# A change to a kernel

A Trainium2 kernel in Tile for eight cores. Each change is traced through the code before it is run; then its result is given, and at the end why.

## The inputs

From the reference program:

~~~python
D_MODEL = 1024
BATCH = 1
SEQ = 1024
DEPTH = 1
N_MIXERS = 2
FNET_GROUPS = 8
FNET_GROUP_DIM = D_MODEL // FNET_GROUPS
DIFF_HEADS = 8
DK = D_MODEL // (2 * DIFF_HEADS)
DV = 2 * DK
QK_WIDTH = DIFF_HEADS * 2 * DK
V_WIDTH = DIFF_HEADS * DV
Q_BLOCK = 128
ALIBI_MAX_BIAS = 8.0
D_FF = 2816
CONV_WIDTH = 3
LN_EPS = 1e-5
ALPHA = (2.0 * DEPTH) ** 0.25
BETA = (8.0 * DEPTH) ** -0.25
kernel_name = "hybrid_fnet_diffattn_encoder"
_drawn_inputs = setup_float32
def setup_float32(seed: int = 0) -> dict:
    key = jax.random.key(0)
    keys = iter(jax.random.split(key, 64))
    def nrm(shape, scale):
        return jax.random.normal(next(keys), shape, jnp.float32) * scale
    def gain(n):
        return 1.0 + nrm((n,), 0.02)
    d = {}
    d["x"] = nrm((BATCH, SEQ, D_MODEL), 1.0)
    d["c"] = nrm((BATCH, D_MODEL), 1.0)
    def ada(prefix):
        d[prefix + "ada_w"] = nrm((D_MODEL, 6 * D_MODEL), 0.5 * D_MODEL ** -0.5)
        d[prefix + "ada_b"] = nrm((6 * D_MODEL,), 0.01)
    def ln(name):
        d[name + "_g"] = gain(D_MODEL)
        d[name + "_b"] = nrm((D_MODEL,), 0.01)
    def ffn(prefix):
        d[prefix + "ffn_w_up"] = nrm((D_MODEL, 2 * D_FF), BETA * D_MODEL ** -0.5)
        d[prefix + "ffn_conv_w"] = nrm((CONV_WIDTH, 2 * D_FF), CONV_WIDTH ** -0.5)
        d[prefix + "ffn_conv_b"] = nrm((2 * D_FF,), 0.01)
        d[prefix + "ffn_w_down"] = nrm((D_FF, D_MODEL), BETA * D_FF ** -0.5)
    ada("l0_")
    d["l0_fnet_w_out"] = nrm((D_MODEL, D_MODEL), BETA * D_MODEL ** -0.5)
    ln("l0_ln_mix")
    ffn("l0_")
    ln("l0_ln_ffn")
    ada("l1_")
    w_qk = nrm((D_MODEL, 2 * QK_WIDTH), D_MODEL ** -0.5)
    w_v = nrm((D_MODEL, V_WIDTH), BETA * D_MODEL ** -0.5)
    d["l1_attn_w_in"] = jnp.concatenate([w_qk, w_v], axis=1)
    d["l1_attn_lambda_q1"] = nrm((DK,), 0.1)
    d["l1_attn_lambda_k1"] = nrm((DK,), 0.1)
    d["l1_attn_lambda_q2"] = nrm((DK,), 0.1)
    d["l1_attn_lambda_k2"] = nrm((DK,), 0.1)
    d["l1_attn_subln_g"] = gain(DV)
    d["l1_attn_w_out"] = nrm((V_WIDTH, D_MODEL), BETA * V_WIDTH ** -0.5)
    ln("l1_ln_mix")
    ffn("l1_")
    ln("l1_ln_ffn")
    return d
def setup_float32(seed=0):
    import zlib
    import numpy as np
    out = dict(_drawn_inputs(seed))
    spreads = {}
    factors = {'l0_ada_b': 8.0,
     'l0_ln_mix_g': 7.338,
     'l0_ln_mix_b': 14.852,
     'l0_ffn_conv_b': 64.0,
     'l0_ln_ffn_g': 8.004,
     'l0_ln_ffn_b': 16.336,
     'l0_ffn_w_up': 3.813,
     'l0_ffn_conv_w': 3.782,
     'l0_ffn_w_down': 3.751}
    for name, (base, spread) in spreads.items():
        noise = np.random.default_rng([zlib.crc32(name.encode()), seed]).standard_normal(out[name].shape)
        drawn = base * np.exp(spread * noise) if base else spread * noise
        out[name] = __import__('jax').numpy.asarray(drawn.astype(out[name].dtype))
    for name, factor in factors.items():
        out[name] = (out[name] * factor).astype(out[name].dtype)
    return out
def setup_inputs():
    return {k: jnp.asarray(v).astype(jnp.bfloat16) for k, v in setup_float32(0).items()}
~~~

## The kernel

This version passes the check below.

~~~python
import math
import numpy as np
import ml_dtypes
import concourse.bass as bass
from concourse import mybir
from concourse.libnrt import (
    TRN2_NUM_CORES_PER_NODE,
    PhysicalAddress,
    get_dma_mask_from_physical,
    logical_to_physical_core_id,
)
BF = mybir.dt.bfloat16
F32 = mybir.dt.float32
AF = mybir.ActivationFunctionType
OP = mybir.AluOpType
MESH = ("core_a", "core_b", "hbm")
G8 = [list(range(8))]
D = 1024
FF = 2816
FS = FF // 8
CH = [(0, 128), (128, 128)]
EPS = 1e-5
ALPHA = 2.0 ** 0.25
def input_shard_spec():
    return {"x": (None, MESH, None), "l0_ada_b": (None,)}
def _tables():
    s = np.arange(256)[:, None]
    m = np.arange(128)[None, :]
    ang = lambda k: 2 * np.pi * ((s * k) % 1024) / 1024
    blocks = []
    for r in (1, 3, 0, 2):
        c, sn = np.cos(ang(4 * m + r)), np.sin(ang(4 * m + r))
        if r == 0:
            sn[:, 0] = np.cos(ang(np.array([[512]])))[:, 0]
        blocks += [c, sn]
    seq = np.stack(blocks, axis=1).reshape(2, 128, 8, 128).transpose(1, 0, 2, 3)
    d = np.arange(128)
    a2 = 2 * np.pi * ((d[:, None] * d[None, :]) % 128) / 128
    norm = 1.0 / math.sqrt(1024 * 128)
    ch = np.concatenate([np.cos(a2) * norm, -np.sin(a2) * norm, np.sin(a2) * norm, np.eye(128)], axis=1)
    bf = ml_dtypes.bfloat16
    return np.ascontiguousarray(seq).astype(bf), ch.astype(bf)
def kernel(tc, ins, outs):
    nc = tc.nc
    seq_np, ch_np = _tables()
    seq_d = nc.inline_tensor(seq_np, name="dft_seq")
    ch_d = nc.inline_tensor(ch_np, name="dft_ch")
    NOSYNC = mybir.DependencyInfo(mybir.DependencyClass.NoSync, mybir.DependencyReason.DATA)
    SYNC = mybir.DependencyInfo(mybir.DependencyClass.Sync, mybir.DependencyReason.DATA)
    ET = mybir.EngineType
    with tc.sbuf_pool(name="sb", bufs=1) as p, tc.psum_pool(name="ps", bufs=1) as pp:
        T = lambda shape, dt, name, tag=None: p.tile(shape, dt, name=name, tag=tag or name)
        P = lambda shape, bank, name, dt=F32: pp.tile(shape, dt, name=name, tag=name, offset=bank * 2048)
        last = [None]
        after = [None]
        def load(out, in_):
            i = nc.sync.dma_start(out=out, in_=in_).ins
            if last[0] is not None:
                tc.add_manual_dep(i, last[0].name, NOSYNC, reason="load order")
            if after[0] is not None:
                tc.add_manual_dep(i, after[0].name, SYNC, reason="load start")
                after[0] = None
            last[0] = i
            return i
        hx = T([128, 8, 128], BF, "hx")
        fr = T([128, 8, 128], BF, "fr")
        ma = [T([128, 8, 3], F32, f"ma{i}") for i in range(2)]
        hall = [[T([128, 8, n, 64], BF, f"hall{a}{j}") for j, n in enumerate((2, 2, 4))] for a in range(2)]
        gr = [T([128, 8, 128], BF, f"gr{t}") for t in range(2)] + [T([128, 6, 128], BF, "gr2")]
        al = T([128, 4, 8, 256], BF, "al")
        def main(cc):
            sems = iter(cc.sems)
            def send(out, src, pattern, kind, **sizes):
                s = next(sems)
                inc = cc.remote_dma_broadcast_einops(out, src, remote_sem=s, **{kind: pattern}, sizes=sizes or None)
                return lambda: cc.wait_inc(s, inc, acquire=[out])
            A2A = ("R p S f -> S p R f", "rearrange")
            AG = ("R p f -> S p R f", "repeat")
            x = T([128, D], BF, "x")
            for h in range(2):
                nc.scalar.dma_start(out=x[:, h * 512:(h + 1) * 512], in_=ins["x"][0, :, h * 512:(h + 1) * 512])
            c8 = T([8, 128], BF, "c8")
            nc.scalar.dma_start(out=c8[:], in_=ins["c"][0].rearrange("(k p) -> k p", p=128))
            chm = T([128, 512], BF, "chm")
            nc.scalar.dma_start(out=chm[:], in_=ch_d[:, :])
            cd, ident = chm[:, 0:128], chm[:, 384:512]
            seq = T([128, 2, 8, 128], BF, "seq")
            eps_t = T([128, 2], F32, "eps_t")
            nc.vector.memset(eps_t[:, 0:1], EPS)
            nc.vector.memset(eps_t[:, 1:2], EPS / (ALPHA * ALPHA))
            warm = T([128, 2], F32, "warm")
            nc.scalar.activation(out=warm[:, 0:1], in_=eps_t[:, 0:1], func=AF.Sqrt)
            pid = nc.sync.partition_id()
            vpid = nc.vector.partition_id()
            ada = ins["l0_ada_w"].rearrange("(k p) n -> p k n", p=128)
            adb = ins["l0_ada_b"]
            aw = {}
            ab = [T([128, 3], BF, f"ab{i}") for i in range(2)]
            def load_ada(i, between=None):
                aw[i] = T([128, 8, 384], BF, f"aw{i}", tag="aw")
                for h in range(2):
                    if h and between:
                        load_gm(between)
                    load(aw[i][:, 4 * h:4 * h + 4], ada[:, 4 * h:4 * h + 4, bass.ds(pid * 384 + i * 3072, 384)])
                load(ab[i][:], adb[bass.ds(pid * 384 + i * 3072, 384)].rearrange("(q p) -> p q", p=128))
            load_ada(0)
            load(seq[:, :, 0:2], seq_d[:, :, 0:2])
            dz = T([128, 512], BF, "dz")
            nc.vector.memset(dz[:], 0.0)
            def spin(n, bank, rhs=None):
                if n == 0:
                    return
                t = P([128, 512], bank, f"spin{len(spins)}")
                spins.append(t)
                for _ in range(n):
                    nc.tensor.matmul(t[:], dz[:, 0:128], dz[:] if rhs is None else rhs, start=True, stop=True)
            spins = []
            spin(11, 7)
            st = T([128, 2, 6], F32, "st0")
            for h in range(2):
                nc.vector.bn_stats(out=st[:, h, :], in_=x[:, h * 512:(h + 1) * 512])
            mv0 = T([128, 2], F32, "mv0")
            rs0 = T([128, 1], F32, "rs0")
            nc.vector.bn_aggr(out=mv0[:], in_=st[:])
            nc.scalar.activation(out=rs0[:], in_=mv0[:, 1:2], func=AF.Sqrt, bias=eps_t[:, 0:1])
            nc.vector.reciprocal(out=rs0[:], in_=rs0[:])
            hn = T([128, D], BF, "hn")
            hn_i = nc.vector.tensor_scalar(out=hn[:], in0=x[:], scalar1=mv0[:, 0:1], scalar2=rs0[:], op0=OP.subtract, op1=OP.mult).ins
            wait_hx = send(hx[:], hn[:].rearrange("p (s f) -> p s f", s=8), *A2A)
            s8 = T([8, 128], BF, "s8")
            nc.scalar.activation(out=s8[:], in_=c8[:], func=AF.Silu)
            cps = P([128, 8], 6, "cps", BF)
            nc.tensor.transpose(cps[:], s8[:], chm[0:8, 384:392])
            cs = T([128, 8], BF, "cs")
            nc.scalar.copy(out=cs[:], in_=cps[:])
            nc.scalar.activation(out=warm[:, 0:1], in_=eps_t[:, 0:1], func=AF.Sqrt)
            rotf = T([128, 256], F32, "rotf")
            nc.scalar.copy(out=rotf[:, 0:128], in_=ident)
            nc.scalar.copy(out=rotf[:, 128:256], in_=ident)
            rot = lambda lanes: rotf[:, lanes:lanes + 128]
            after[0] = hn_i
            load(seq[:, :, 2:4], seq_d[:, :, 2:4])
            load(seq[:, :, 4:8], seq_d[:, :, 4:8])
            wo = T([128, 8, D], BF, "wo")
            wod = ins["l0_fnet_w_out"].rearrange("(g p) n -> p g n", p=128)
            def load_wo(*parts):
                for g, h0, *h1 in parts:
                    c = slice(512 * h0, 512 * (h1[0] if h1 else h0 + 1))
                    load(wo[:, g, c], wod[:, g, c])
            load_wo((0, 0, 2), (1, 0))
            def ada_matmuls(i, bank):
                mps = P([128, 3], bank, f"mps{i}")
                for q in range(3):
                    for k in range(8):
                        nc.tensor.matmul(mps[:, q:q + 1], aw[i][:, k, q * 128:(q + 1) * 128], cs[:, k:k + 1], start=(k == 0), stop=(i == 0 and k == 7))
                    if i:
                        nc.tensor.matmul(mps[:, q:q + 1], ident, ab[i][:, q:q + 1], start=False, stop=True)
                return mps
            def ada_vectors(i, mps):
                mo = T([128, 3], F32, f"mo{i}")
                if i:
                    mo_i = nc.scalar.copy(out=mo[:], in_=mps[:]).ins
                else:
                    mo_i = nc.vector.tensor_tensor(out=mo[:], in0=mps[:], in1=ab[i][:], op=OP.add).ins
                return ma[i][:].rearrange("p r q -> p (r q)"), send(ma[i][:], mo[:], *AG), mo_i
            mps = ada_matmuls(0, 7)
            spin(2, 6)
            wait_hx()
            he = T([128, 4, 128], BF, "he")
            ho = T([128, 4, 128], BF, "ho")
            nb = T([128, 2, 128], BF, "nb")
            hee = T([128, 2, 128], BF, "hee")
            heo = T([128, 2, 128], BF, "heo")
            nc.vector.tensor_tensor(out=ho[:], in0=hx[:, 0:4], in1=hx[:, 4:8], op=OP.subtract)
            nc.vector.tensor_tensor(out=nb[:], in0=hx[:, 6:8], in1=hx[:, 2:4], op=OP.subtract)
            ma1, wait_ma1, mo_i = ada_vectors(0, mps)
            after[0] = mo_i
            load_wo((1, 1), (2, 0, 2), (3, 0, 2), (4, 0, 2), (5, 0))
            nc.vector.tensor_tensor(out=he[:], in0=hx[:, 0:4], in1=hx[:, 4:8], op=OP.add)
            nc.vector.tensor_tensor(out=hee[:], in0=he[:, 0:2], in1=he[:, 2:4], op=OP.add)
            nc.vector.tensor_tensor(out=heo[:], in0=he[:, 0:2], in1=he[:, 2:4], op=OP.subtract)
            a_, b_ = ho[:, 0:2], ho[:, 2:4]
            Pt = T([128, 514], BF, "Pt")
            Qt = T([128, 514], BF, "Qt")
            nc.gpsimd.memset(Qt[:, 0:514:512], 0.0)
            C1, S1, C3, S3, C0, S0, C2, S2 = range(8)
            plans = [
                ("po", 0, [[(a_, C1), (nb, S1)], [(a_, C3), (b_, S3)]]),
                ("qo", 1, [[(a_, S1), (b_, C1)], [(a_, S3), (nb, C3)]]),
                ("ee", 2, [[(hee, C0)], [(hee, S0)]]),
                ("eo", 3, [[(heo, C2)], [(heo, S2)]]),
            ]
            sc1 = T([128, 1], F32, "sc1")
            shv = T([128, 1], BF, "shv")
            chs = T([128, 384], BF, "chs")
            for nm, bank, groups in plans:
                ps = P([128, 2, 128], bank, nm)
                for q, terms in enumerate(groups):
                    mm = [(src, tb, i) for src, tb in terms for i in range(2)]
                    for n, (src, tb, i) in enumerate(mm):
                        nc.tensor.matmul(ps[:, q, :], src[:, i, :], seq[:, i, tb, :], start=(n == 0), stop=(n == len(mm) - 1))
                t4 = lambda t: t[:, 0:512].rearrange("p (m q) -> p q m", q=4)
                if nm == "po":
                    nc.scalar.copy(out=t4(Pt)[:, 1::2, :], in_=ps[:])
                elif nm == "qo":
                    nc.vector.tensor_copy(out=t4(Qt)[:, 1::2, :], in_=ps[:])
                elif nm == "ee":
                    nc.vector.tensor_copy(out=Pt[:, 0:512:4], in_=ps[:, 0, :])
                    nc.vector.tensor_copy(out=Pt[:, 512:513], in_=ps[:, 1, 0:1])
                    nc.vector.tensor_copy(out=Qt[:, 4:512:4], in_=ps[:, 1, 1:128])
                else:
                    nc.scalar.copy(out=Pt[:, 2:512:4], in_=ps[:, 0, :])
                    nc.scalar.copy(out=Qt[:, 2:512:4], in_=ps[:, 1, :])
            wait_ma1()
            nc.vector.tensor_scalar(out=sc1[:], in0=ma1[:, bass.ds(vpid + 8, 1)], scalar1=1.0, scalar2=None, op0=OP.add)
            nc.vector.tensor_scalar(out=shv[:], in0=ma1[:, bass.ds(vpid, 1)], scalar1=1024.0, scalar2=None, op0=OP.mult)
            nc.vector.tensor_scalar(out=chs[:], in0=chm[:, 0:384], scalar1=sc1[:], scalar2=None, op0=OP.mult)
            fT = T([128, D], BF, "fT")
            fq = [P([128, 256], bank, f"fq{j}") for j, bank in enumerate((4, 6, 5, 7))]
            cols = (slice(0, 256), slice(256, 512), slice(512, 256, -1), slice(256, 0, -1))
            for j, sl in enumerate(cols):
                nc.tensor.matmul(fq[j][:], chs[:, 0:128], Pt[:, sl], start=True, stop=False)
                if j == 0:
                    nc.tensor.matmul(fq[0][:, 0:1], cd, shv[:], start=False, stop=False)
            for j, sl in enumerate(cols):
                nc.tensor.matmul(fq[j][:], chs[:, 128:256] if j < 2 else chs[:, 256:384], Qt[:, sl], start=False, stop=True)
            for j in range(4):
                o = fT[:, 256 * j:256 * j + 256]
                if j % 2:
                    nc.scalar.copy(out=o, in_=fq[j][:])
                else:
                    ft_i = nc.vector.tensor_copy(out=o, in_=fq[j][:]).ins
            wait_fr = send(fr[:], fT[:].rearrange("p (s f) -> p s f", s=8), *A2A)
            def gate_columns(i, col):
                gc = T([128, 8], BF, f"gc{i}")
                nc.vector.tensor_scalar(out=gc[:], in0=col, scalar1=1.0 / ALPHA, scalar2=None, op0=OP.mult)
                return gc
            def gate_rows(i, gc, bank, parts):
                w, l = D // parts, 128 // parts
                ps = P([128, w], bank, f"gps{i}")
                for c in range(w // 128):
                    for h in range(parts):
                        k = h * (w // 128) + c
                        nc.tensor.matmul(ps[h * l:(h + 1) * l, c * 128:(c + 1) * 128], gc[:, k:k + 1].to_broadcast([128, l]), ident, start=True, stop=True)
                return ps
            gps = gate_rows(0, gate_columns(0, ma1[:, 16:24]), 6, 2)
            g1b = T([128, 512], BF, "g1b")
            nc.scalar.copy(out=g1b[:], in_=gps[:])
            spin(5, 0)
            xh = T([128, 2, 512], BF, "xh")
            gm = {nm: T([128, w], BF, nm) for nm, w in (("mix_g", 512), ("mix_b", 512), ("ffn_g", 256), ("ffn_b", 256))}
            def load_gm(nm):
                w = gm[nm].shape[1]
                l = w // 8
                load(gm[nm][:], ins["l0_ln_" + nm].rearrange("(h w) -> h w", w=w)[:, None, :].to_broadcast([D // w, l, w]))
            after[0] = ft_i
            load_wo((5, 1), (6, 0, 2), (7, 0, 2))
            for h in range(2):
                load(xh[h * 64:h * 64 + 64], ins["x"][0].rearrange("(a q) d -> q a d", q=64)[:, :, h * 512:(h + 1) * 512])
            load_ada(1, "mix_g")
            load_gm("mix_b")
            cv = T([4, 2, FS], BF, "cv")
            load(cv[0:3], ins["l0_ffn_conv_w"].rearrange("w (h f) -> w h f", h=2)[:, :, bass.ds(pid * FS, FS)])
            load(cv[3:4], ins["l0_ffn_conv_b"][None, :].rearrange("w (h f) -> w h f", h=2)[:, :, bass.ds(pid * FS, FS)])
            wu = T([128, 8, 2, FS], BF, "wu")
            wud = ins["l0_ffn_w_up"].rearrange("(k p) (h n) -> p k h n", p=128, h=2)
            KO = [0, 4, 1, 5, 2, 6, 3, 7]
            def load_wu(ks):
                for k in ks:
                    load(wu[:, k], wud[:, k, :, bass.ds(pid * FS, FS)])
            load_wu(KO[:3])
            same = T([128, 128], F32, "same")
            lane = T([128, 4, 6], F32, "lane")
            nc.vector.tensor_tensor(out=same[:], in0=rot(0), in1=rot(32), op=OP.add)
            nc.vector.tensor_tensor(out=same[:], in0=same[:], in1=rot(64), op=OP.add)
            nc.vector.tensor_tensor(out=same[:], in0=same[:], in1=rot(96), op=OP.add)
            nc.vector.memset(lane[:], 0.0)
            for j in range(4):
                nc.vector.memset(lane[32 * j:32 * j + 32, j, :], 1.0)
            wait_fr()
            yp = [P([128, 512], 4 + a, f"yp{a}") for a in range(2)]
            for a, gs in ((0, range(7)), (1, range(2)), (0, (7,)), (1, range(2, 8))):
                for g in gs:
                    for h in range(2):
                        nc.tensor.matmul(yp[a][h * 64:h * 64 + 64, :], fr[:, g, a * 64:a * 64 + 64], wo[:, g, h * 512:(h + 1) * 512], start=(g == 0), stop=(g == 7))
            ma2 = None
            sc2 = T([128, 8], F32, "sc2")
            cwf = T([128, 7, 4], F32, "cwf")
            h2 = [T([128, 8, 64], BF, f"h2{a}") for a in range(2)]
            x1 = [T([128, 512], BF, f"x1{a}") for a in range(2)]
            wait_h = [[None] * 3, [None] * 3]
            h2_i = [None, None]
            def front(a):
                bank = (6, 5)[a]
                tile = lambda nm, w=512, dt=BF: T([128, w], dt, f"{nm}a{a}")
                y, z, m, xn = (tile("res_" + c) for c in "yzmn")
                def means(nm, src, which):
                    s6, mv, rs = (tile(nm + c, w, F32) for c, w in (("s6", 6), ("mv", 2), ("rs", 1)))
                    sp = P([128, 2, 6], bank, f"{nm}sp{a}")
                    nc.vector.bn_stats(out=s6[:], in_=src)
                    yield
                    for h in range(2):
                        nc.tensor.matmul(sp[:, h, :], rot(64 * h), s6[:], start=True, stop=True)
                    yield
                    nc.vector.bn_aggr(out=mv[:], in_=sp[:])
                    nc.scalar.activation(out=rs[:], in_=mv[:, 1:2], func=AF.Sqrt, bias=eps_t[:, which:which + 1])
                    yield mv[:, 0:1], rs[:]
                if a:
                    yc = tile("res_c")
                    nc.scalar.copy(out=yc[:], in_=yp[a][:])
                    yield "c"
                    nc.vector.tensor_tensor(out=y[:], in0=yc[:], in1=g1b[:], op=OP.mult)
                else:
                    nc.vector.tensor_tensor(out=y[:], in0=yp[a][:], in1=g1b[:], op=OP.mult)
                yield "y"
                (nc.gpsimd if a else nc.vector).tensor_tensor(out=z[:], in0=y[:], in1=xh[:, a, :], op=OP.add)
                yield "z"
                for l, mr in zip("bsa", means("mz", z[:], 1)):
                    yield l
                mu, rs = mr
                nc.vector.scalar_tensor_tensor(out=m[:], in0=z[:], scalar=mu, in1=gm["mix_g"][:], op0=OP.subtract, op1=OP.mult)
                yield "m"
                nc.vector.reciprocal(out=rs, in_=rs)
                yield "r"
                nc.vector.scalar_tensor_tensor(out=x1[a][:], in0=m[:], scalar=rs, in1=gm["mix_b"][:], op0=OP.mult, op1=OP.add)
                yield "x"
                for l, mr in zip("BSA", means("mx", x1[a][:], 0)):
                    yield l
                mu, rs = mr
                nc.vector.reciprocal(out=rs, in_=rs)
                nc.vector.tensor_scalar(out=xn[:], in0=x1[a][:], scalar1=mu, scalar2=rs, op0=OP.subtract, op1=OP.mult)
                yield "N"
                tp = [P([128, 2, 128], (7, 3 + 2 * a)[e], f"tp{a}{e}", BF) for e in range(2)]
                for c in range(4):
                    nc.tensor.transpose(tp[c % 2][:, c // 2, :], xn[:, c * 128:(c + 1) * 128], ident)
                yield "T"
                for c in range(4):
                    for h in range(2):
                        k = c + 4 * h
                        src, dst = tp[c % 2][:, c // 2, h * 64:h * 64 + 64], h2[a][:, 2 * c + h, :]
                        if c % 2:
                            i = nc.scalar.activation(out=dst, in_=src, func=AF.Identity, scale=sc2[:, k:k + 1], bias=ma2[:, k:k + 1])
                        else:
                            i = nc.vector.tensor_scalar(out=dst, in0=src, scalar1=sc2[:, k:k + 1], scalar2=ma2[:, k:k + 1], op0=OP.mult, op1=OP.add)
                h2_i[a] = i.ins
                for j, (c, n) in enumerate(((0, 2), (2, 2), (4, 4))):
                    wait_h[a][j] = send(hall[a][j][:].rearrange("p r c q -> p r (c q)"), h2[a][:, c:c + n].rearrange("p c q -> p (c q)"), *AG)
                yield "H"
            def h_rows(a, k):
                c, h = k % 4, k // 4
                return hall[a][min(c, 2)][:, :, h + (2 if c == 3 else 0), :]
            us = {}
            x1p = [P([128, 2, 256], bank, f"x1p{a}") for a, bank in ((0, 6), (1, 4))]
            def quarter_rows(a):
                for b in range(2):
                    for j in range(4):
                        lane0 = 64 * (j // 2) + 32 * b
                        nc.tensor.matmul(x1p[a][32 * j:32 * j + 32, b, :], ident[:, lane0:lane0 + 32], x1[a][:, (j % 2) * 256:(j % 2) * 256 + 256], start=True, stop=True)
            def conv_columns():
                cwp = P([128, 7, 4], 4, "cwp", BF)
                for hf in range(2):
                    for c in range(2):
                        nc.tensor.transpose(cwp[:, hf * 3 + c, :], cv[:, hf, c * 128:c * 128 + 128], chm[0:4, 384:388])
                    for b in range(2):
                        nc.tensor.transpose(cwp[64 * b:64 * b + 64, hf * 3 + 2, :], cv[:, hf, 256:320], chm[0:4, 384:388])
                        l = 64 * (1 - hf) + 32 * b
                        nc.tensor.transpose(cwp[l:l + 32, 6, :], cv[:, hf, 320:352], chm[0:4, 384:388])
                return cwp
            edge = [T([128, 2, 10], BF, f"edge{i}") for i in range(3)]
            for e in edge:
                nc.vector.memset(e[:], 0.0)
            BLOCKS = {(0, 1): [(0, 8, 0)], (0, 0): [(0, 8, 2)], (1, 1): [(0, 4, 0), (4, 4, 1)], (1, 0): [(0, 4, 2), (4, 2, 3), (6, 2, 7)]}
            def open_up(t):
                for hf in (1, 0):
                    us[t, hf] = [P([128, n, 2, 64], bank, f"u{t}{hf}{r}") for r, n, bank in BLOCKS[t, hf]]
            def up(t, hf, part, r0, n, a, k):
                o = CH[t][0]
                b0 = r0 - BLOCKS[t, hf][part][0]
                nc.tensor.matmul(us[t, hf][part][:, b0:b0 + n, a, :], wu[:, k, hf, o:o + 128], h_rows(a, k)[:, r0:r0 + n], start=(a == 0 and k == 0), stop=(a == 1 and k == 7))
            FIRST = [(k, hf) for k in KO for hf in (1, 0)]
            def up_first(steps):
                for k, hf in steps:
                    for h in range(2):
                        up(0, hf, 0, 4 * h, 4, 0, k)
            ups = 0
            fronts = [front(0), front(1)]
            for word in ("0yzb 1c 1y 0s spin3 1z 0am ada1 mo1 0r 0x 0B spin4 0S 1b 1s spin2 0A 1a 0N 0T spin5 mod2 0H 1m gate2 copies 1r 1x 1B up up 1S up up up 1A 1N up up 1T 1H quarters").split():
                if word == "ada1":
                    mps = ada_matmuls(1, 1)
                elif word == "mo1":
                    ma2, wait_ma2, mo1_i = ada_vectors(1, mps)
                    after[0] = mo1_i
                    load_wu(KO[3:])
                elif word == "mod2":
                    wait_ma2()
                    nc.vector.tensor_scalar(out=sc2[:], in0=ma2[:, 8:16], scalar1=1.0, scalar2=None, op0=OP.add)
                    gc2 = gate_columns(1, ma2[:, 16:24])
                elif word == "gate2":
                    gps = gate_rows(1, gc2, 6, 4)
                    cwp = conv_columns()
                elif word == "copies":
                    g2b = T([128, 256], BF, "g2b")
                    nc.scalar.copy(out=g2b[:], in_=gps[:])
                    nc.scalar.copy(out=cwf[:], in_=cwp[:])
                elif word == "quarters":
                    quarter_rows(1)
                    quarter_rows(0)
                elif word == "up":
                    if not us:
                        open_up(0)
                        wait_h[0][0]()
                    elif ups in (4, 8):
                        wait_h[0][ups // 4]()
                    up_first(FIRST[ups:ups + 1])
                    ups += 1
                elif word[:4] == "spin":
                    spin(int(word[4:]), 0)
                else:
                    for l in word[1:]:
                        assert next(fronts[int(word[0])]) == l
            tc.keep_in_program_order(nc.gpsimd.memset(al[:], 0.0))
            nc.scalar.activation(out=warm[:, 1:2], in_=eps_t[:, 0:1], func=AF.Gelu)
            after[0] = h2_i[1]
            wd = T([128, 2, 8, D], BF, "wd")
            wd2 = T([128, 6, D], BF, "wd2")
            wds = ins["l0_ffn_w_down"].rearrange("(r f) n -> f r n", r=8)
            for t, (o, n) in enumerate(CH[:2]):
                for r in range(0, 8, 2):
                    load(wd[:, t, r:r + 2], wds[o:o + n, r:r + 2])
            wdr = ins["l0_ffn_w_down"].rearrange("(r g f) n -> r f g n", r=8, f=16)
            for r in range(8):
                load(wd2[16 * r:16 * r + 16], wdr[r][:, 16:22])
            load_gm("ffn_g")
            load_gm("ffn_b")
            x1q = T([128, 2, 2, 256], BF, "x1q")
            wait_g = {}
            up_first(FIRST[ups:8])
            wait_h[0][2]()
            up_first(FIRST[8:])
            for hf in (1, 0):
                for j, ks in enumerate((KO[:2], KO[2:4], KO[4:])):
                    if hf:
                        wait_h[1][j]()
                    for k in ks:
                        for h in range(2):
                            up(0, hf, 0, 4 * h, 4, 1, k)
            for a in range(2):
                nc.vector.tensor_copy(out=x1q[:, a], in_=x1p[a][:])
            A2A_G = "R (i f) S q -> S (R f) i q", "rearrange"
            f_, v_, gl_, ga_ = {}, {}, {}, {}
            def conv(t, hf):
                us_ = [u[:].rearrange("p r a q -> p (r a q)") for u in us[t, hf]]
                ff = T([128, D], F32, f"f{t}{hf}", tag=f"f{hf}" if t == 0 else f"f1{hf}")
                vv = v_[t, hf] = T([128, D], BF, f"v{t}{hf}", tag=f"v{t}{hf}")
                w = lambda i: cwf[:, hf * 3 + t, i:i + 1]
                def stt(out, u, i, add):
                    nc.vector.scalar_tensor_tensor(out=out, in0=u, scalar=w(i), in1=add, op0=OP.mult, op1=OP.add)
                c0 = 0
                for h, u in enumerate(us_):
                    m = u.shape[1]
                    c1 = c0 + m
                    nc.scalar.activation(out=ff[:, c0:c1], in_=u, func=AF.Identity, scale=w(1), bias=w(3))
                    yield
                    stt(ff[:, c0 + 1:c1], u[:, 0:m - 1], 0, ff[:, c0 + 1:c1])
                    if h:
                        before = us_[h - 1]
                        stt(ff[:, c0:c0 + 1], before[:, before.shape[1] - 1:], 0, ff[:, c0:c0 + 1])
                        stt(vv[:, c0 - 1:c0], u[:, 0:1], 2, ff[:, c0 - 1:c0])
                    stt(vv[:, c0:c1 - 1], u[:, 1:m], 2, ff[:, c0:c1 - 1])
                    c0 = c1
                    yield
                nc.vector.tensor_copy(out=vv[:, D - 1:D], in_=ff[:, D - 1:D])
                yield
            half = lambda nm, tag, dt=BF: T([128, D], dt, nm, tag=tag)[:, 0:512].rearrange("p (r q) -> p r q", q=64)
            ALL = slice(0, 8)
            uz, uy1, uy0 = (P([128, 8, 64], 4 + i, "u" + nm) for i, nm in enumerate(("z", "y1", "y0")))
            es01, es2 = P([128, 2, 2, 8], 7, "es01"), P([128, 2, 8], 3, "es2")
            es = [es01[:, 0], es01[:, 1], es2[:]]
            def up_rest(u, hf, a, l, o, n, k):
                nc.tensor.matmul(u[l:l + n], wu[:, k, hf, o:o + n], h_rows(a, k), start=(k == 0), stop=(k == 7))
            def edge_conv(x, u, ci, swap, nm, f, vtag):
                w = lambda i: cwf[:, ci, i:i + 1]
                e = edge[x]
                ef = e[:].rearrange("p a b -> p (a b)")
                nc.scalar.copy(out=e[:, :, 0:8], in_=u[:, :, 0:64:63].rearrange("p r q -> p q r"))
                nc.scalar.activation(out=f, in_=u[:], func=AF.Identity, scale=w(1), bias=w(3))
                yield
                for l in range(0, 128, swap):
                    a = (l // swap) % 2
                    src = l + swap - 2 * swap * a
                    mv = ef[:, a:a + 18].rearrange("p (x y) -> p x y", y=9)[:, :, 0:8]
                    nc.tensor.matmul(es[x][l:l + swap], ident[:, src:src + swap], mv, start=True, stop=True)
                yield
                v = half("v" + nm, vtag)
                stt = lambda out, u, i, add: nc.vector.scalar_tensor_tensor(out=out, in0=u, scalar=w(i), in1=add, op0=OP.mult, op1=OP.add)
                stt(f[:, :, 1:64], u[:, :, 0:63], 0, f[:, :, 1:64])
                yield v
                stt(f[:, :, 0], es[x][:, 1], 0, f[:, :, 0])
                stt(v[:, :, 0:63], u[:, :, 1:64], 2, f[:, :, 0:63])
                stt(v[:, :, 63], es[x][:, 0], 2, f[:, :, 63])
                yield
            for hf in (1, 0):
                for _ in conv(0, hf):
                    pass
            for k in KO:
                for hf in range(2):
                    for a in range(2):
                        up_rest(uz, hf, a, 64 * (1 - hf) + 32 * a, 320, 32, k)
            fzy = T([128, D], F32, "fzy0", tag="f1")[:].rearrange("p (x r q) -> p x r q", x=2, q=64)
            cz = edge_conv(0, uz, 6, 32, "z", fzy[:, 0], "v11")
            cy1 = edge_conv(1, uy1, 5, 64, "y1", half("fy1", "f0", F32), "v10")
            cy0 = edge_conv(2, uy0, 2, 64, "y0", fzy[:, 1], "v01")
            def up_y(u, hf):
                for k in KO:
                    for a in range(2):
                        up_rest(u, hf, a, 64 * a, 256, 64, k)
            next(cz)
            up_y(uy1, 1)
            next(cz)
            vz = next(cz)
            next(cz)
            gl0 = T([128, D], BF, "glu0", tag="gl0")
            ga0 = T([128, D], BF, "ga0")
            nc.scalar.activation(out=gl0[:], in_=v_[0, 1][:], func=AF.Gelu)
            nc.gpsimd.tensor_tensor(out=ga0[:], in0=gl0[:], in1=v_[0, 0][:], op=OP.mult)
            wait_g[0] = send(gr[0][:], ga0[:].rearrange("p (s f) -> p s f", s=8), *A2A)
            next(cy1)
            up_y(uy0, 0)
            next(cy1)
            vy1 = next(cy1)
            next(cy1)
            next(cy0)
            glz, gly = half("glz", "gl1"), half("gly", "gl0")
            nc.scalar.activation(out=glz[64:128], in_=vz[0:64], func=AF.Gelu)
            nc.scalar.activation(out=gly, in_=vy1, func=AF.Gelu)
            open_up(1)
            def up_one(hf, part, ks):
                r0, n, _ = BLOCKS[1, hf][part]
                for k in ks:
                    for a in range(2):
                        up(1, hf, part, r0, n, a, k)
            up_one(1, 0, KO[:4])
            next(cy0)
            vy0 = next(cy0)
            next(cy0)
            up_one(1, 0, KO[4:])
            up_one(1, 1, KO)
            for part in range(3):
                up_one(0, part, KO)
            c11 = conv(1, 1)
            next(c11)
            gaz = T([128, 8, 64], BF, "gaz")
            gay = T([128, 8, 64], BF, "gay")
            nc.gpsimd.tensor_tensor(out=gaz[64:128], in0=glz[64:128], in1=vz[64:128], op=OP.mult)
            nc.gpsimd.tensor_tensor(out=gay[:], in0=gly, in1=vy0, op=OP.mult)
            wait_z = [send(gr[2][:, 4:6, 64 * a:64 * a + 64], gaz[64 + 32 * a:96 + 32 * a], *A2A_G, f=16) for a in range(2)]
            wait_z += [send(gr[2][:, 0:4, 64 * a:64 * a + 64], gay[64 * a:64 * a + 64], *A2A_G, f=16) for a in range(2)]
            wait_g[2] = lambda: [w() for w in wait_z]
            c10 = conv(1, 0)
            next(c11)
            next(c11)
            next(c10)
            for _ in c11:
                pass
            gl1 = T([128, D], BF, "glu1", tag="gl1")
            ga1 = T([128, D], BF, "ga1")
            nc.scalar.activation(out=gl1[:], in_=v_[1, 1][:], func=AF.Gelu)
            next(c10)
            next(c10)
            nc.gpsimd.tensor_tensor(out=ga1[:, 0:510], in0=gl1[:, 0:510], in1=v_[1, 0][:, 0:510], op=OP.mult)
            next(c10)
            next(c10)
            nc.vector.tensor_tensor(out=ga1[:, 510:766], in0=gl1[:, 510:766], in1=v_[1, 0][:, 510:766], op=OP.mult)
            next(c10)
            next(c10)
            nc.vector.tensor_tensor(out=ga1[:, 766:D], in0=gl1[:, 766:D], in1=v_[1, 0][:, 766:D], op=OP.mult)
            wait_g[1] = send(gr[1][:], ga1[:].rearrange("p (s f) -> p s f", s=8), *A2A)
            nc.scalar.activation(out=warm[:, 0:1], in_=eps_t[:, 0:1], func=AF.Sqrt)
            y2 = [P([128, 256], 4 + i, f"y2{i}") for i in range(4)]
            def down(i, t):
                for r in range(8 if t < 2 else 6):
                    w = wd[:, t, r] if t < 2 else wd2[:, r]
                    for j in range(4):
                        nc.tensor.matmul(y2[i][32 * j:32 * j + 32, :], gr[t][:, r, 32 * i:32 * i + 32], w[:, 256 * j:256 * j + 256], start=(t == 0 and r == 0), stop=(t == 1 and r == 7))
            fin = T([128, 4, 256], BF, "fin")
            def back_chain(i):
                t = f"b{i}"
                y, z, m = (T([128, 256], BF, f"res_{c}b{i}") for c in "yzm")
                s6, s24 = T([128, 6], F32, "s6" + t), T([128, 4, 6], F32, "s24" + t)
                sp = P([128, 4, 6], i, "sp" + t)
                mv, rs = T([128, 2], F32, "mv" + t), T([128, 1], F32, "rs" + t)
                flat = lambda x: x[:].rearrange("p a b -> p (a b)")
                nc.vector.tensor_tensor(out=y[:], in0=y2[i][:], in1=g2b[:], op=OP.mult)
                yield
                nc.vector.tensor_tensor(out=z[:], in0=y[:], in1=x1q[:, i // 2, i % 2], op=OP.add)
                yield
                nc.vector.bn_stats(out=s6[:], in_=z[:])
                yield
                nc.vector.tensor_tensor(out=s24[:], in0=s6[:, None, :].to_broadcast([128, 4, 6]), in1=lane[:], op=OP.mult)
                yield
                nc.tensor.matmul(flat(sp), same[:], flat(s24), start=True, stop=True)
                yield
                nc.vector.bn_aggr(out=mv[:], in_=sp[:])
                nc.scalar.activation(out=rs[:], in_=mv[:, 1:2], func=AF.Sqrt, bias=eps_t[:, 1:2])
                yield
                nc.vector.scalar_tensor_tensor(out=m[:], in0=z[:], scalar=mv[:, 0:1], in1=gm["ffn_g"][:], op0=OP.subtract, op1=OP.mult)
                yield
                nc.vector.reciprocal(out=rs[:], in_=rs[:])
                yield
                nc.vector.scalar_tensor_tensor(out=fin[:, i], in0=m[:], scalar=rs[:], in1=gm["ffn_b"][:], op0=OP.mult, op1=OP.add)
                yield
            back = [back_chain(i) for i in range(4)]
            wait_g[0]()
            wait_g[2]()
            for i in range(2):
                down(i, 0)
                down(i, 2)
            down(2, 0)
            wait_g[1]()
            for piece in ((0, 1), (1, 1), (2, 2), "00000", (2, 1), "1101011", (3, 0), (3, 2), (3, 1), "002121121223232323323333"):
                if isinstance(piece, tuple):
                    down(*piece)
                else:
                    for i in piece:
                        next(back[int(i)], None)
            return fin
        shared = [hx, fr, *ma, *hall[0], *hall[1], *gr]
        with tc.manual_schedule(engines={ET.PE, ET.DVE, ET.Activation}):
            with tc.collective(replica_groups=G8, shared_outs=[s[:] for s in shared], sems=16) as cc:
                fin = main(cc)
        NODE = TRN2_NUM_CORES_PER_NODE
        with tc.collective(replica_groups=G8, shared_outs=[al[:]], sems=4) as cc:
            for i in range(4):
                for arm in tc.SwitchCoreId([ET.Pool], n=4 * NODE):
                    rank = arm.logical % 8
                    base = arm.logical % NODE - rank
                    phys = [logical_to_physical_core_id(base + r, arm.node_id_4, trn_type="TRN2") for r in range(8)]
                    assert phys[rank] == arm.pa.phys
                    mask = [get_dma_mask_from_physical(q, phys[0]) for q in phys]
                    pa = PhysicalAddress.from_phys(phys[0])
                    cc.remote_dma(al[:, i, rank, :], fin[:, i, :], remote_sem=cc.sems[i], pid=pa.pnc, routing_id=pa.rid, dma_engine_mask=mask[rank])
                    if not rank:
                        cc.wait_inc(cc.sems[i], sum(bin(m).count("1") for m in mask), acquire=[al[:, i]])
        ov = outs[0][0].rearrange("(r i q) (j c) -> i j q r c", i=4, q=32, j=4)
        for i in range(4):
            for j in range(4):
                lanes = slice(32 * j, 32 * j + 32)
                nc.sync.dma_start(out=ov[i][j], in_=al[lanes, i])
~~~

## The check

Each version is built for the chip and then run in the instruction-level simulator with its race detector on. The run must end, and the outputs must be finite and agree with the reference within bounds. A version can fail by a data race, a semaphore race, a deadlock, NaN or inf, wrong values, a read of memory that it has not written, or a refusal by the build. The simulator fills memory that was never written with NaN and refuses most reads of bytes that still belong to an earlier tile. Tile gives a tile its slot at its first write; tiles of one tag take their slots in the order in which the code first writes them, while other ready work may be reordered; a deadlock over slots is found when the kernel is built. The race detector takes semaphore waits and drains, with what follows from them, as order. Queue order serves between TensorE's matmuls and transposes, except in the row-tile case below; on another engine it does not order a compute instruction's write after an earlier compute instruction's read, whatever the distance. It also counts as data races, when nothing orders them, two engines on one PSUM bank and 32-partition quadrant, reads included; two matmuls from different row tiles of one tiling mode into one bank and quadrant; and two Pool instructions in which different Q7 cores both read or both write the same 16 partitions, the cores being counted from each operand's start partition. A wait on an engine's compute instruction covers its earlier compute instructions. Most reads of SBUF or PSUM bytes last written under another tensor's name are refused, padding included.

## Change 1, to the kernel above

~~~diff
--- before.py
+++ after.py
@@ -369,7 +369,7 @@
             edge = [T([128, 2, 10], BF, f"edge{i}") for i in range(3)]
             for e in edge:
                 nc.vector.memset(e[:], 0.0)
-            BLOCKS = {(0, 1): [(0, 8, 0)], (0, 0): [(0, 8, 2)], (1, 1): [(0, 4, 0), (4, 4, 1)], (1, 0): [(0, 4, 2), (4, 2, 3), (6, 2, 7)]}
+            BLOCKS = {(0, 1): [(0, 8, 0)], (0, 0): [(0, 8, 2)], (1, 1): [(0, 4, 0), (4, 4, 1)], (1, 0): [(0, 2, 2), (2, 2, 3), (4, 2, 7), (6, 2, 6)]}
             def open_up(t):
                 for hf in (1, 0):
                     us[t, hf] = [P([128, n, 2, 64], bank, f"u{t}{hf}{r}") for r, n, bank in BLOCKS[t, hf]]
@@ -384,7 +384,7 @@
                         up(0, hf, 0, 4 * h, 4, 0, k)
             ups = 0
             fronts = [front(0), front(1)]
-            for word in ("0yzb 1c 1y 0s spin3 1z 0am ada1 mo1 0r 0x 0B spin4 0S 1b 1s spin2 0A 1a 0N 0T spin5 mod2 0H 1m gate2 copies 1r 1x 1B up up 1S up up up 1A 1N up up 1T 1H quarters").split():
+            for word in ("0yzb 1c 1y 0s spin4 1z 0am ada1 mo1 0r 0x 0B conv spin2 0S 1b 1s spin2 0A 1a 0N 0T spin5 mod2 0H 1m gate2 spin3 1r 1x 1B up up up 1S up up up 1A 1N 1T up up 1H quarters").split():
                 if word == "ada1":
                     mps = ada_matmuls(1, 1)
                 elif word == "mo1":
@@ -397,11 +397,10 @@
                     gc2 = gate_columns(1, ma2[:, 16:24])
                 elif word == "gate2":
                     gps = gate_rows(1, gc2, 6, 4)
-                    cwp = conv_columns()
-                elif word == "copies":
                     g2b = T([128, 256], BF, "g2b")
                     nc.scalar.copy(out=g2b[:], in_=gps[:])
-                    nc.scalar.copy(out=cwf[:], in_=cwp[:])
+                elif word == "conv":
+                    nc.scalar.copy(out=cwf[:], in_=conv_columns()[:])
                 elif word == "quarters":
                     quarter_rows(1)
                     quarter_rows(0)
@@ -545,7 +544,7 @@
             next(cy0)
             up_one(1, 0, KO[4:])
             up_one(1, 1, KO)
-            for part in range(3):
+            for part in range(4):
                 up_one(0, part, KO)
             c11 = conv(1, 1)
             next(c11)
@@ -562,6 +561,8 @@
             next(c10)
             for _ in c11:
                 pass
+            next(c10)
+            next(c10)
             gl1 = T([128, D], BF, "glu1", tag="gl1")
             ga1 = T([128, D], BF, "ga1")
             nc.scalar.activation(out=gl1[:], in_=v_[1, 1][:], func=AF.Gelu)
@@ -570,15 +571,15 @@
             nc.gpsimd.tensor_tensor(out=ga1[:, 0:510], in0=gl1[:, 0:510], in1=v_[1, 0][:, 0:510], op=OP.mult)
             next(c10)
             next(c10)
-            nc.vector.tensor_tensor(out=ga1[:, 510:766], in0=gl1[:, 510:766], in1=v_[1, 0][:, 510:766], op=OP.mult)
-            next(c10)
-            next(c10)
+            nc.gpsimd.tensor_tensor(out=ga1[:, 510:766], in0=gl1[:, 510:766], in1=v_[1, 0][:, 510:766], op=OP.mult)
+            for _ in c10:
+                pass
             nc.vector.tensor_tensor(out=ga1[:, 766:D], in0=gl1[:, 766:D], in1=v_[1, 0][:, 766:D], op=OP.mult)
             wait_g[1] = send(gr[1][:], ga1[:].rearrange("p (s f) -> p s f", s=8), *A2A)
             nc.scalar.activation(out=warm[:, 0:1], in_=eps_t[:, 0:1], func=AF.Sqrt)
             y2 = [P([128, 256], 4 + i, f"y2{i}") for i in range(4)]
-            def down(i, t):
-                for r in range(8 if t < 2 else 6):
+            def down(i, t, *rows):
+                for r in range(*rows or (8 if t < 2 else 6,)):
                     w = wd[:, t, r] if t < 2 else wd2[:, r]
                     for j in range(4):
                         nc.tensor.matmul(y2[i][32 * j:32 * j + 32, :], gr[t][:, r, 32 * i:32 * i + 32], w[:, 256 * j:256 * j + 256], start=(t == 0 and r == 0), stop=(t == 1 and r == 7))
@@ -617,7 +618,7 @@
                 down(i, 2)
             down(2, 0)
             wait_g[1]()
-            for piece in ((0, 1), (1, 1), (2, 2), "00000", (2, 1), "1101011", (3, 0), (3, 2), (3, 1), "002121121223232323323333"):
+            for piece in ((0, 1), (1, 1), (2, 2), "00000", (2, 1), "1101011", (3, 0), (3, 2), "0021211221", (3, 1, 0, 4), "2", (3, 1, 4, 8), "222333323333"):
                 if isinstance(piece, tuple):
                     down(*piece)
                 else:
~~~

### Trace

1. The hunks in order.
 - `BLOCKS[1, 0]` becomes four two-row parts in banks 2, 3, 7, 6 (formerly 4+2+2 rows in 2, 3, 7). New PSUM tile `u103` in bank 6.
 - The word list: spin counts change, `conv` is new after `0B`, `spin3` comes after `gate2`, there are eight `up` words for seven, and `1T` moves ahead of two `up`s.
 - `gate2` now holds the `g2b` copy. `conv` holds the transposes into bank 4 and the `cwf` copy.
 - `range(3)` becomes `range(4)` over parts.
 - Two `next(c10)` come before `gl1`. `ga1[:, 510:766]` moves to Pool, and `for _ in c10` drains the generator.
 - `down` takes optional row bounds.
 - The piece list of the tail is rewritten: `down(3, 1)` is split 0–4 and 4–8, and the `back` strings are re-cut.

2. Bank 6 for `u103`. Is anything alive there? `uy0` is the third of `4 + i`, so bank 6, read by `cy0`. Its fourth step, holding `stt(v[:, :, 0:63], u[:, :, 1:64], ...)`, runs at the last `next(cy0)`, before `up_one(1, 0, KO[4:])`. `u103` is first written in `up_one(0, 3, KO)`, later in the PE order, and Tile makes that write wait for those reads. The next holder is `y2[2]`, first written by `down(2, 0)`, in program order after `c10` is drained. PE waits there on DVE work whose own inputs PE has already issued, so no cycle forms.

3. Shapes and flags of the parts. `up_one` gives r0=0,2,4,6 and n=2, so `b0`=0 each time. The output is `[128,2,64]` and `h_rows(a, k)[:, r0:r0+2]` is `[128,2,64]`. A part is 2·2·64·4 = 1024 bytes, inside one 2 KiB bank. `start` falls on k=0, a=0 only. The Trainium skill's PSUM page states that the first flagged matmul clears the bits of the whole bank on its quadrants, so a=1, k=0 overwrites and later ones add. The sums are right.

4. The steps of `conv(1, 0)`. Four blocks give 8 yields plus one for the last column: 9. Column ranges start at 0, 256, 512, 768.
 - Step 1: activation of block 0. The new pair is steps 2 and 3: stt of block 0, activation of block 1. The pair after `gl1` is steps 4 and 5: block 1 writes `vv[255]` and `vv[256:511]`.
 - The first Pool product reads columns 0–509: written.
 - Steps 6 and 7: block 2 writes 511 and 512–766. The second Pool product reads 510–765: written.
 - The drain runs steps 8 and 9, writing 767, 768–1022 and 1023. The DVE product reads 766–1023: written.
 The generator is fully consumed and the columns agree.

5. Pool now has two consecutive products on `ga1`. Do different Q7 cores meet on one partition group? All operands start at partition 0 and cover 128, so each core serves the same 16 partitions in both. The columns are disjoint. Operands are SBUF bf16, legal on Pool. The later DVE writes to `vv` begin at column 767, past the Pool read. Nothing conflicts.

6. Tags: `v10` passes from `vy1`, last read by the `gly` activation, to `v_[1, 0]`, first written at step 2. `gl1` passes from `glz`, read by the `gaz` product, to `glu1`. The order of first writes is unchanged.

7. `conv` after `0B`. Bank 4 held `yp[0]`, whose last read is `0y`. `x1p[1]` takes bank 4 at `quarters`, after the `cwf` copy. Inputs: `cv` is loaded ahead of `load_wu(KO[:3])`, gated only by `ft_i`, so PE waits for it without needing a later instruction. The transposes fill `cwp` indices 0–6 on all partitions: 0, 1, 3, 4 whole, 2 and 5 in two halves of 64, 6 in four quarters. All are 4 wide, an even run, which the PSUM page requires for 2-byte transposes to land in place. `cwf` is first read by the convolutions, far later.

8. Words. Front 0 runs y z b s a m r x B S A N T H. Front 1 runs c y z b s a m r x B S A N T H. Every assert holds. `spin3` after `gate2` writes bank 0 before `open_up(0)`, PE only. With eight `up`s, `ups` takes 0–7: waits are at 0 and 4, `FIRST[8:8]` is empty, and `wait_h[0][2]()` is called once afterwards. `1T` uses banks 7 and 5 while the first `up`s use 0–3: no overlap.

9. `down`: `range(*rows or (...,))` parses as the star of the whole `or`, so `(3, 1, 0, 4)` gives rows 0–3 and the later piece rows 4–7. `stop` falls on t=1, r=7. The interposed `sp` matmul of chain 2 goes to bank 2, not bank 7. The accumulation stands.

10. The `back` strings. How many steps does a chain need? The yields follow: `y`, `z`, `bn_stats`, `s24`, the matmul, `bn_aggr` with Sqrt, `m`, `reciprocal`, `fin`. Nine, and the ninth `next` executes the write of `fin[:, i]`.
 - Chain 0: "00000" 5, "1101011" 2, "0021211221" 2: 9.
 - Chain 1: 5 in "1101011", 4 in "0021211221": 9.
 - Chain 2: 4 in "0021211221", 1 in "2", 4 in "222333323333": 9.
 - Chain 3: only "222333323333", which splits as 222, 333, 323, 333, so 0+3+2+3 = 8.
 The old string had nine 3s and nine 2s. Chain 3 therefore stops after `nc.vector.reciprocal`.

11. Does anything else advance `back[3]`? The loop is followed directly by `return fin`. So `fin[:, 3]` has no writer: the only write into `fin` is `out=fin[:, i]`. `fin` has its own tag and one allocation, and columns 768–1023 of each partition stay unwritten.

12. The reader: `cc.remote_dma(al[:, i, rank, :], fin[:, i, :], ...)` runs for i=3 on every core, and the result goes through `al[lanes, i]` to `ov[3][j]`. The `al` memset to zero is overwritten by that transfer. The source bytes are never written, so NaN on the simulator.

13. Weighing. The PSUM re-blocking, the step counts of `c10`, the moved transposes and the split `down` all close. The eight 3s in the last string are certain on every schedule and every core: the DMA of `fin[:, 3, :]` reads memory that nobody wrote. The forecast is a failure by that read; the NaN would reach a quarter of the output if the read itself were let through.

Verdict before the run: it reads memory that it has not written, or goes out of bounds (chance of passing: 3 in 100).

### Result

The version read memory that it had not written, or went out of bounds.

~~~text
concourse.bass_interp.WorkerFailure: Worker process crashed during simulation: 1 (exit code 1), 6 (exit code 1), 7 (exit code 1), 8 (exit code 1)
Worker 1 raised RuntimeError: Attempt to read data for sbuf tensor fin_963 (id: 119) accessed memory that's uninitialized
(The other workers' errors are in this exception's `raised`, and on stderr.)
~~~

## Trying a fix

Step 10 found it: the last string gives `back[3]` eight of its nine steps. The message's `fin_963` is the tile `fin`, whose columns of `fin[:, 3]` stay unwritten, and worker 1 raised the error on reading it. One more 3 must be supplied.

~~~diff
--- before.py
+++ after.py
@@ -619,5 +619,5 @@
             down(2, 0)
             wait_g[1]()
-            for piece in ((0, 1), (1, 1), (2, 2), "00000", (2, 1), "1101011", (3, 0), (3, 2), "0021211221", (3, 1, 0, 4), "2", (3, 1, 4, 8), "222333323333"):
+            for piece in ((0, 1), (1, 1), (2, 2), "00000", (2, 1), "1101011", (3, 0), (3, 2), "0021211221", (3, 1, 0, 4), "2", (3, 1, 4, 8), "2223333233333"):
                 if isinstance(piece, tuple):
                     down(*piece)
~~~

The last string now holds four 2s and nine 3s, so every chain takes nine steps and `fin[:, 3]` is written before the transfer. The added step is one DVE instruction on finished inputs; it takes no new tile and no bank. What remains is a fault that the crash hid, in the bank 6 block, the moved `conv` word or the Pool product. Their orders and column counts close on recounting. Chance of passing: 91 in 100.

The patched version passed the check.

The run confirms the count: with a ninth 3 in the last string, the build, the race detector and the comparison all pass. It does not test the bank 6 part, the `conv` word or the Pool product singly, and the patched version was not run on a chip. The patch cures the fault by emitting the missing write and gives up no part of the change. Draining `back[3]` after the loop would serve too.

## Why change 1 failed

The deciding rule comes from the code: a generator's instructions are emitted only when it is advanced, and `next(back[int(i)], None)` advances one chain by one step for each digit. A missing digit raises nothing while the schedule is built.

Before the change, the nine 3s of "002121121223232323323333" brought the last chain to its write. Dependency tracking cannot help afterwards: there is no write to wait for.

A chip would be harmed: with no instruction writing those columns, a quarter of the output would come from whatever SBUF held (not run).

The trace in hindsight. The forecast was right. Step 10 decided it, by counting nine yields against eight 3s; step 11 closed the way out by finding no other advance and no other writer of `fin`. Both hold on recounting. Steps 1 and 2 misname the new bank 6 tile: in `f"u{t}{hf}{r}"` the `r` is the row start taken from `BLOCKS`, so the tile is `u106` and not `u103`; its bank, its part index 3 and the argument about it stand. The patched version keeps the bank 6 part, the nine steps of `c10`, the earlier `conv` word and the split `down(3, ...)`, so its one passing run agrees with steps 2 to 9 closing them, without testing any of them alone. Step 11's slice rests on the counts and on the repair, which adds one 3; the message names only the tensor. Step 13's "every core" is shown for worker 1 alone by text, with 6, 7 and 8 listed as crashed too.

To carry over. When a hand-written schedule string that advances generators is re-cut, count each digit over all pieces against the generator's yields, and check that the step holding the final write is reached.
